# A change to a kernel

A Trainium2 kernel in raw Bass. Each change is traced through the code before it is run; then its result is given, and at the end why.

## The inputs

From the reference program:

~~~python
D_MODEL = 1024
BATCH = 1
SEQ = 256
DEPTH = 1
D_MIX = D_MODEL
ATT_HEADS = 8
ATT_HEAD_DIM = 64
ATT_WIDTH = ATT_HEADS * ATT_HEAD_DIM
DILATED_PATTERNS = ((128, 1), (512, 4), (2048, 16))
Q_BLOCK = 128
ROPE_THETA = 10000.0
GLA_HEADS = 4
GLA_KEY_DIM = 64
GLA_VAL_DIM = 128
GLA_KEY_WIDTH = GLA_HEADS * GLA_KEY_DIM
GLA_VAL_WIDTH = GLA_HEADS * GLA_VAL_DIM
GLA_GATE_RANK = 16
GLA_GATE_NORMALIZER = 16.0
GLA_CHUNK = 64
IN_SPLITS = (ATT_WIDTH, ATT_WIDTH, ATT_WIDTH, GLA_KEY_WIDTH, GLA_KEY_WIDTH,
             GLA_VAL_WIDTH, GLA_VAL_WIDTH, GLA_GATE_RANK)
D_IN = sum(IN_SPLITS)
N_EXPERTS = 32
TOP_K = 4
D_FF = D_MODEL
SWIGLU_LIMIT = 7.0
SWIGLU_ALPHA = 1.702
MOE_BLOCK = 128
NORM_EPS = 1e-6
N_MOD = 6
DN_HEADS = 4
DN_HEAD_DIM = 128
DN_WIDTH = DN_HEADS * DN_HEAD_DIM
DN_CONV = 4
DN_CHUNK = 64
MB_HEADS = 8
MB_HEAD_DIM = 64
MB_WIDTH = MB_HEADS * MB_HEAD_DIM
MB_BLOCK = 256
MB_TOPK = 3
MB_QCHUNK = 32
N_BRANCH = 2
DEPTH_3 = 2
CHUNK = 64
HGRN_BLOCK = 16
A_DK = 128
def setup_inputs(seed=0):
    out = dict(first_inputs(seed))
    for name, value in second_inputs(seed + 1).items():
        if name != "x":
            out[name + "_2"] = value
    for name, value in third_inputs(seed + 2).items():
        if name != "x":
            out[name + "_3"] = value
    return out
def setup_inputs(seed=0):
    import zlib
    import numpy as np
    out = dict(_drawn_inputs(seed))
    spreads = {}
    factors = {'b_gate': 2.745,
     'router_b': 2.98,
     'b_gate_up': 7.382,
     'b_down': 8.0,
     'g_post_ffn': 3.481,
     'g_pre_2': 5.869,
     'g_post_2': 8.0,
     'dn_norm_g_2': 8.0,
     'norm_mix_g_3': 6.987,
     'norm_ffn_g_3': 7.462,
     'hgrn_norm_g_3': 8.0,
     'odd_conv_b_3': 200.0,
     'odd_norm_g_3': 200.0,
     'ffn_conv_b_3': 8.0,
     'final_g_3': 21.263,
     'odd_conv_w_3': 3.844}
    for name, (base, spread) in spreads.items():
        noise = np.random.default_rng([zlib.crc32(name.encode()), seed]).standard_normal(out[name].shape)
        drawn = base * np.exp(spread * noise) if base else spread * noise
        out[name] = jnp.asarray(drawn.astype(out[name].dtype))
    for name, factor in factors.items():
        out[name] = (out[name] * factor).astype(out[name].dtype)
    return out
~~~

## The kernel

This version passes the check below. Parts that the changes do not touch are left out, as marked.

~~~python
from contextlib import ExitStack
import itertools
import numpy as np
import concourse.bass as bass
from concourse import mybir
ALU = mybir.AluOpType
ACT = mybir.ActivationFunctionType
F32 = mybir.dt.float32
U32 = mybir.dt.uint32
I32 = mybir.dt.int32
AX = mybir.AxisListType
ADD, SUB, MUL, MAX, MIN = ALU.add, ALU.subtract, ALU.mult, ALU.max, ALU.min
# ... lines 13 to 15 left out
E_N = 32
# ... lines 17 to 53 left out
    at, cols, n = {}, [], 0
    for name, v in c.items():
        v = np.ascontiguousarray(v, dtype=np.float32)
        at[name] = (n, n + v.shape[1])
        n += v.shape[1]
        cols.append(v)
    return at, np.concatenate(cols, axis=1)
# ... lines 61 to 78 left out
class Marks:
    def __init__(self, sems, known):
        self.first, self.known, self.made, self.gone, self.variant = sems[0], known, {}, {}, ""
    def __call__(self, *key):
        return (self.first, 1) if self.known is None else self.known.made[key]
    def number(self, *key):
        return 0 if self.known is None else self.known.made[key]
    def leavers(self, *key):
        return [] if self.known is None else self.known.gone[key]
class Tally:
    def __init__(self, sem, at):
        self.sem, self.at, self.n = sem, at, 0
# ... lines 91 to 99 left out
        self.at.made[key] = (self.sem, self.n)
    def leave(self, *key):
        left = self.at.gone.setdefault(key, [])
        if (self.sem, self.n) not in left:
            left.append((self.sem, self.n))
class Banks:
    def __init__(self, ps, at, lo=0, hi=8):
        self.ps, self.at, self.lo, self.n, self.k = ps, at, lo, hi - lo, 0
        self.user, self.held = [()] * (hi - lo), set()
    def take(self, e, *key, hold=False):
        while self.k % self.n in self.held:
            self.k += 1
        i = self.k % self.n
        self.k += 1
        due = {}
        for user in self.user[i]:
            for sem, n in self.at.leavers(*user):
                due[sem.name] = max(due.get(sem.name, (0, sem)), (n, sem), key=lambda d: d[0])
        for n, sem in due.values():
            e.wait_ge(sem, n)
        self.user[i] = (("bank",) + key,)
        self.at.made[("bank", self.at.variant) + key] = self.lo + i
        if hold:
            self.held.add(i)
        return self.ps[:, self.lo + i, :]
# ... lines 125 to 128 left out
class Ring:
    def __init__(self, slots, sems, at, n):
        self.slots, self.sems, self.at, self.k, self.turn = slots, sems, at, 0, list(range(n))
        self.user, self.uses = [None] * len(slots), [0] * len(slots)
# ... lines 133 to 137 left out
    def fetch(self, e, src, n, *key, first=None):
        i = self.turn[self.k % len(self.turn)]
        self.k += 1
        if self.user[i] is not None:
            for sem, v in self.at.leavers(*self.user[i]):
# ... lines 143 to 145 left out
        self.user[i] = ("w",) + key
# ... lines 147 to 286 left out
def build(nc, T, out):
    at_c, _ = const_table()
    with ExitStack() as ctx:
        m = memory(nc, ctx)
        ps = ctx.enter_context(nc.psum_tensor("ps", [128, 8, 512], F32))
# ... lines 292 to 304 left out
def programs(T, out, m, ps, sems, slots, at_c, at):
    pe, act, dve, pool = (Tally(sems[x], at) for x in (
        "psum_ready", "scalar_written", "vector_written", "gpsimd_written"))
    bank = Banks(ps, at)
# ... lines 309 to 311 left out
    def C(name, a=0, b=None):
        lo, hi = at_c[name]
        return CT[:, lo + a:(hi if b is None else lo + b)]
# ... lines 315 to 323 left out
    def own(e, tally):
        if tally.n:
            e.wait_ge(*tally.now)
    def end(tally, who, stage):
        tally.name("end", stage, who)
    def join(e, stage):
        for who in ENGINES:
            sem, n = at("end", stage, who)
# ... lines 332 to 466 left out
    ADA = []
    for l, (src, c0, ccol, kind, rest) in enumerate((
# ... lines 469 to 482 left out
        for j in range(2 if kind == "row" else 4):
            ADA.append((kind, src, c0 + 512 * j, ccol, j, rest, sum(1 for a in ADA if a[0] == "row") // 2))
    def ada_load(e, n):
        ring.load(e, ADA[n][1][:, ADA[n][2]:ADA[n][2] + 512], 1024, 512, "ada", n)
    def row_load_pool(e, n):
# ... lines 488 to 491 left out
        if gain is not None:
# ... lines 493 to 496 left out
    ROW_BEFORE, ROWS_LANDED, before, landed = {}, {}, None, 0
    for n, a in enumerate(ADA):
        if a[0] == "row":
            if a[4] == 0:
                ROW_BEFORE[n] = before
                landed += 16 if a[5][1] is None else 32
# ... lines 503 to 511 left out
    def ada_acc_dve(e, n, ks=range(8), lo=0):
# ... lines 513 to 515 left out
        if ks[0] == 0:
# ... lines 517 to 519 left out
            if BEFORE[n] is not None:
# ... lines 521 to 540 left out
    def ada_sum_pe(e, n):
        kind, _, _, _, j, rest, _ = ADA[n]
# ... lines 543 to 578 left out
    def ada_put_dve(e, n):
        kind, _, _, _, j, rest, _ = ADA[n]
        b = bank("ada", n)
        e.wait_ge(*at("ada summed", n))
        if kind == "cols":
            bias, g, slot = rest
# ... lines 585 to 617 left out
        _, gain, slot = rest
        o = GR[:, slot, 512 * j:512 * j + 512]
        if gain is not None:
# ... lines 621 to 649 left out
    def turned_act(e, tag, dst, n, scale=None, shift=None):
        for k in range(0, n, 4):
            e.wait_ge(*at(tag, "f", k))
            b = bank(tag, "f", k)
            for j in range(2):
                o, i = dst[:, k + j, :], b[:, j * 256:j * 256 + 256]
                if scale is None or scale(k + j) is None:
                    e.activation(o, i, ACT.Copy).then_inc(*act())
                elif shift is None:
# ... lines 659 to 663 left out
    def turned_dve(e, tag, dst, n, scale=None, shift=None):
        for k in range(2, n, 4):
            e.wait_ge(*at(tag, "f", k))
            b = bank(tag, "f", k)
            for j in range(2):
                o, i = dst[:, k + j, :], b[:, j * 256:j * 256 + 256]
                if scale is None or scale(k + j) is None:
                    e.tensor_copy(o, i).then_inc(*dve())
                elif shift is None:
# ... lines 673 to 685 left out
    def feats_pe(e, tag, wkey, w, n, HT, hook=None, after_=0):
        e.wait_ge(*at("w", *wkey))
        for j in range(0, n, 2):
            b = bank.take(e, tag, j)
            for i in range(2):
                ins = feat_pe(e, b[:, i * 256:i * 256 + 256], w, (j + i) * 128, 128, HT)
                if hook is not None and j + i == after_:
# ... lines 693 to 695 left out
    def first_feats_pe(e, stage, tag, wkey, HT, t, hook=None):
# ... lines 697 to 701 left out
        for j in (0, 2):
            b = bank(tag, j) if t else bank.take(e, tag, j, hold=True)
            for i in range(2):
# ... lines 705 to 710 left out
                if hook is not None and j + i == 2:
# ... lines 712 to 751 left out
    def out_pe(e, tag, parts, OT, hook=None, ready=None):
# ... lines 753 to 758 left out
        for hf, t, s in order:
# ... lines 760 to 764 left out
            if ready is not None and (hf, t) == (0, 0):
                ready(e, s)
            if hook is not None and (hf, t, s) == order[-1]:
# ... lines 768 to 874 left out
    def post_norm_dve(e, o, row, f, tag, slot, between=(), last=None, parts=((0, 0), (0, 1), (1, 0)), early=False):
# ... lines 876 to 883 left out
        if last is not None:
            last(e)
# ... lines 886 to 954 left out
    def attention_dve(e, tag, f, mask, PT, O, step=None):
        for t in range(2):
# ... lines 957 to 968 left out
            for h in range(0, 8, 2):
# ... lines 970 to 975 left out
                if step is not None:
# ... lines 977 to 989 left out
    def headnorm_dve(e, tag, src, nh, SQ, r, gate, O, left=()):
# ... lines 991 to 996 left out
        if left:
            dve.leave("bank", *left)
# ... lines 999 to 1031 left out
    def first_pool(e):
# ... lines 1033 to 1038 left out
        end(pool, "pool", "first")
# ... lines 1040 to 1086 left out
    def first_pe(e):
# ... lines 1088 to 1181 left out
        end(pe, "pe", "first")
# ... lines 1183 to 1191 left out
    def first_act(e):
        bb, la, qd, ki, ke = (flat3(x) for x in (F1.bb, F1.la, F1.qd, F1.ki, F1.ke))
        last = F1.bb[:, :, :].rearrange("p a (n c) -> p (a n) c", c=64)[:, :, 63]
# ... lines 1195 to 1207 left out
        e.activation(F1.al[:, :, :].rearrange("p a n -> p (a n)"), last, ACT.Exp, scale=1.0 / 16).then_inc(*act("al"))
# ... lines 1209 to 1227 left out
        end(act, "act", "first")
# ... lines 1229 to 1246 left out
    def first_dve(e):
# ... lines 1248 to 1338 left out
        post_norm_dve(e, "out1", 1, m.moe, "moe", 1, last=open_slots, parts=((0, 0), (1, 0)))
        end(dve, "dve", "first")
# ... lines 1341 to 1352 left out
    PAIRS = [("pair", p) for p in range(E_N // 2)]
    RESTS = [("rest", i) for i in range(E_N)]
# ... lines 1355 to 1357 left out
    gu_bank, bank2 = Banks(ps, at, 0, 4), Banks(ps, at, 4, 8)
# ... lines 1359 to 1362 left out
    def before(x, n=1):
        return (x[0], x[1] - n) if x[1] >= n else None
    def after(e, x, *what):
        if x is not None:
# ... lines 1367 to 1408 left out
    def gather_pe(e, x):
        e.wait_ge(*at(x, "pg"))
        for k in range(0, 8, 4):
            b = bank2.take(e, x, "xe", k)
# ... lines 1413 to 1417 left out
        b = bank2.take(e, x, "pgt")
# ... lines 1419 to 1434 left out
    def gate_up_pe(e, x, h, kh):
        es = members(x)
        n = 128 // len(es)
        if kh == 0:
            if h == 0:
                e.wait_ge(*at(x, "xe out"))
            for q in (2 * h, 2 * h + 1):
                gu_bank.take(e, x, "gu", q)
# ... lines 1443 to 1457 left out
    def clamped_dve(e, u, tally, x, key, to, bank_key):
        v = FM.T1[:, :].rearrange("p (n a) -> p n a", a=2)
        e.tensor_scalar(v[:, :, 0], u[:, :, 0], 7.0, None, MIN).then_inc(*tally(x, "min", *key))
        e.tensor_scalar(v[:, :, 1], u[:, :, 1], 7.0, -7.0, MIN, MAX).then_inc(*tally())
        if bank_key:
            tally.leave("bank", *bank_key)
        own(e, tally)
        e.scalar_tensor_tensor(out=v[:, :, 1], in0=v[:, :, 1], scalar=1.0, in1=v[:, :, 0], op0=ADD, op1=MUL).then_inc(*tally())
        e.wait_ge(*at(x, "sig", *key))
        own(e, tally)
        e.tensor_tensor(to.rearrange("s (j p) -> s p j", j=2), v[:, :, 1].rearrange("s (p j) -> s p j", j=2),
                        FM.T2[:, :].rearrange("s (p j) -> s p j", j=2), MUL).then_inc(*tally(x, "act", *key))
# ... lines 1470 to 1485 left out
    def expert_turn_pe(e, x, d):
        e.wait_ge(*at(x, "act", 2 * d + 1))
        b = bank2.take(e, x, "turned", d)
# ... lines 1489 to 1498 left out
    def down_pe(e, x, d, ks):
        es = members(x)
        n = 128 // len(es)
        if ks[0] == 0:
            if d == 0:
                for hf in range(2):
                    bank2.take(e, x, "down", hf, hold=True)
# ... lines 1506 to 1508 left out
        for hf in range(2):
# ... lines 1510 to 1515 left out
            if ks[-1] == 3 and d == 1:
                ins.then_inc(*pe(x, "down", hf))
                bank2.drop(x, "down", hf)
# ... lines 1519 to 1529 left out
    def scatter_pe(e, x):
        e.wait_ge(*at(x, "y"))
        e.wait_ge(*at(x, "pgt"))
        for t in range(2):
            for hf in range(2):
                b = gu_bank.take(e, x, "sc", t, hf)
                e.matmul(b, FM.PGT[:, side(x), cols(t)], Y_[:, hf * 512:hf * 512 + 512], start=True, stop=True,
                         skip_group_check=True).then_inc(*pe(x, "sc", t, hf))
        pe.name(x, "scattered")
    def scatter_dve(e, x, *key):
        tally = wide["dve"] if key else dve
        own(e, dve)
        own(e, wide["dve"])
        for t in range(2):
            for hf in range(2):
                o = FM.ACCM[:, t, hf * 512:hf * 512 + 512]
                e.wait_ge(*at(x, "sc", *key, t, hf))
                e.tensor_tensor(o, o, bank(x, "sc", *key, t, hf), ADD).then_inc(*tally(x, "acc"))
                tally.leave("bank", x, "sc", *key, t, hf)
# ... lines 1549 to 1562 left out
    def more_gather_pe(e, x, j):
        e.wait_ge(*at(x, "pg", j))
        b = bank2.take(e, x, "xe", j, 0)
# ... lines 1566 to 1570 left out
        b = bank2.take(e, x, "pgt", j)
# ... lines 1572 to 1583 left out
    def more_gate_up_pe(e, x, j, h):
        ex_, row = members(x)[j], slice(32 * j, 32 * j + 1)
        b = bank2.take(e, x, "gu", h, j)
# ... lines 1587 to 1607 left out
    def more_down_pe(e, x, j):
        ex_ = members(x)[j]
        e.wait_ge(*at(x, "act", 1, j))
        b = bank2.take(e, x, "turned", "more", j)
# ... lines 1612 to 1614 left out
        b = bank2.take(e, x, "down", "more", j)
# ... lines 1616 to 1627 left out
        for t in range(2):
            for hf in range(2):
                b, rows = bank2.take(e, x, "sc", j, t, hf), slice(64 * hf, 64 * hf + 64)
# ... lines 1631 to 1641 left out
    def more(e, x, over, who, part, *args):
        extra = wide[who]
        for j in range(2):
            n, users = extra.n, [list(b.user) for b in (gu_bank, bank2)]
# ... lines 1646 to 1651 left out
            if who == "pe":
                for b, user in zip((gu_bank, bank2), users):
                    b.user = [u + tuple(v for v in w if v not in u) for u, w in zip(user, b.user)]
# ... lines 1655 to 1673 left out
    def between_pe(e, p):
        if p:
            scatter_pe(e, PAIRS[p - 1])
        else:
            down_bias_pe(e)
        if p + 1 < len(PAIRS):
            gather_pe(e, PAIRS[p + 1])
    def pair_act(e, x):
# ... lines 1682 to 1687 left out
        if p + 1 < len(PAIRS):
            gather_act(e, PAIRS[p + 1])
# ... lines 1690 to 1698 left out
    def pair_dve(e, x):
        p = x[1]
        over = overs(e, x)
        e.wait_ge(*at(x, "pg turned"))
        more(e, x, over, "dve", more_gather_dve)
        if p + 1 < len(PAIRS):
            gather_dve(e, PAIRS[p + 1])
        gate_up_dve(e, x, 0)
        gate_up_dve(e, x, 1)
        more(e, x, over, "dve", more_gate_up_dve, 0)
        before_dve(e, p)
        gate_up_dve(e, x, 2)
        gate_up_dve(e, x, 3)
        more(e, x, over, "dve", more_gate_up_dve, 1)
        more(e, x, over, "dve", scatter_dve)
    def before_dve(e, p):
        if p:
            scatter_dve(e, PAIRS[p - 1])
        else:
            down_bias_dve(e)
    def down_bias_pe(e):
        e.wait_ge(*at("GT", "out"))
        for t in range(2):
            for hf in range(2):
                b = bank2.take(e, "BD", t, hf)
                e.matmul(b, FM.GT[:, cols(t)], FM.BD[:, hf * 512:hf * 512 + 512], start=True, stop=True,
                         skip_group_check=True).then_inc(*pe("BD", t, hf))
    def down_bias_dve(e):
        for t in range(2):
            for hf in range(2):
                e.wait_ge(*at("BD", t, hf))
                e.tensor_copy(FM.ACCM[:, t, hf * 512:hf * 512 + 512], bank("BD", t, hf)).then_inc(*dve())
                dve.leave("bank", "BD", t, hf)
    def rest_pe(e):
        for x in RESTS:
            gather_pe(e, x)
            for h in range(2):
                gate_up_pe(e, x, h, 0)
                gate_up_pe(e, x, h, 1)
            expert_turn_pe(e, x, 0)
            down_pe(e, x, 0, range(4))
            expert_turn_pe(e, x, 1)
            down_pe(e, x, 1, range(4))
            scatter_pe(e, x)
    def rest_act(e):
        for x in RESTS:
            bias_act(e, x)
            gather_act(e, x)
            for q in range(4):
                gate_up_act(e, x, q)
            for d in range(2):
                expert_turn_act(e, x, d)
            down_act(e, x)
    def rest_dve(e):
        for x in RESTS:
            after(e, before(x), "pg turned")
            gather_dve(e, x)
            for q in range(4):
                gate_up_dve(e, x, q)
            scatter_dve(e, x)
    def rest_pool(e):
        for x in RESTS:
            bias_pool(e, x)
# ... lines 1762 to 1772 stand in the diff
            taken.__exit__(None, None, None)
            with e.Else():
                for s, a, z in zip(slots, uses, ring.uses):
                    if z > a:
                        e.wait_ge(s, 16 * a)
                        e.sem_inc(s, 16 * (z - a))
            return
        join(e, "pairs")
        n, rows_ = tally.n, n_bias[0]
        body(e)
# ... lines 1783 to 1789 stand in the diff
                e.wait_ge(sems["bias_rows_landed"], rows_)
                e.sem_inc(sems["bias_rows_landed"], n_bias[0] - rows_)
    def moe_sync(e):
        ring.use(8)
        opened = {4: at("rows used"), 5: at("rows used"), 6: at("gla", "out", 1), 7: at("att1", "o", 1)}
        for x in PAIRS:
            pair_sync(e, x, opened)
        rest(e, rest_sync, None, "sync")
        ring.use(4)
    def router_load_pool(e):
        e.wait_ge(*at("att1", "s", 1, 1))
        e.dma_start(FM.RW[:, :, :], T["router_w"][0].rearrange("(p k) e -> p k e", k=8)).then_inc(sems["router_landed"], 16)
        e.dma_start(FM.RB[:, :], T["router_b"].broadcast_to([128, 32])).then_inc(sems["router_landed"], 16)
        e.wait_ge(*at("glo", 1))
        e.wait_ge(*at("hn1", 0, "in"))
        e.dma_start(FM.BD, T["b_down"][0]).then_inc(sems["router_landed"], 16)
    def moe_pool(e):
# ... lines 1807 to 1813 stand in the diff
        e.wait_ge(sems["router_landed"], 48)
        for t in range(2):
            e.wait_ge(*at("moe", "act", t))
            e.wait_ge(*at("moe", "dve", t))
            b = bank.take(e, "router", t)
            for k in range(8):
                ins = e.matmul(b[:, 0:32], FM.HT[:, k, cols(t)], FM.RW[:, k, :], start=k == 0, stop=k == 7, skip_group_check=True)
            ins.then_inc(*pe("router", t))
        ada_rows_sum_pe(e, 15)
        b = bank.take(e, "ranks")
        e.wait_ge(*at("chosen", 1))
        e.matmul(b[:, 0:32], C("SU"), FM.sl[:, 0, :], start=True, stop=True, skip_group_check=True)
        e.matmul(b[:, 32:64], ones, FM.sl[:, 0, :], start=True, stop=False, skip_group_check=True)
        e.matmul(b[:, 32:64], C("SU"), FM.sl[:, 1, :], start=False, stop=True, skip_group_check=True)
        e.matmul(b[:, 64:96], ones, FM.sl[:, 0, :], start=True, stop=False, skip_group_check=True)
        e.matmul(b[:, 64:96], ones, FM.sl[:, 1, :], start=False, stop=True, skip_group_check=True).then_inc(*pe("ranks"))
        b = bank.take(e, "GT")
        e.wait_ge(*at("gates"))
        for t in range(2):
            ins = e.transpose(b[0:32, cols(t)], FM.G[:, t, :], ident)
        ins.then_inc(*pe("GT"))
        gu_bank.user, bank2.user = bank.user[0:4], bank.user[4:8]
        gather_pe(e, PAIRS[0])
# ... lines 1837 to 1845 stand in the diff
        end(pe, "pe", "moe")
    def moe_act(e):
        for t in range(2):
            e.wait_ge(*at("chosen", t))
            e.activation(FM.w4[:, 3, :], FM.lg[:, t, :], ACT.Exp, bias=FM.c4[:, t, 1:2]).then_inc(*act("weights", t))
            e.wait_ge(*at("weighed", t))
        bias_act(e, PAIRS[0])
        e.wait_ge(*at("GT"))
        e.activation(FM.GT[:, :], bank("GT")[0:32, 0:256], ACT.Copy).then_inc(*act("GT", "out"))
        act.leave("bank", "GT")
        gather_act(e, PAIRS[0])
        e.wait_ge(*at("flags"))
        for x in PAIRS:
# ... lines 1859 to 1865 stand in the diff
        for t in range(2):
            for hf in range(2):
                squares_act(e, 32, t, hf, FM.ACCM[:, t, half_of(hf)], FM.A1[:, 0:512], "experts", "root", t)
            if t == 0:
                x_squares_act(e, m.second, "second", 0)
        norm_put_act(e, m.second, "second", 2, 0, 1)
        x_squares_act(e, m.second, "second", 1)
        norm_put_act(e, m.second, "second", 2, 1, 0)
        end(act, "act", "moe")
    def moe_dve(e):
        lg, G, rk, sl, m8, w4, c4 = FM.lg, FM.G, FM.rk, FM.sl, FM.m8, FM.w4, FM.c4
        gt, eq, cs, x = (w4[:, i, :] for i in range(4))
        e.wait_ge(sems["router_landed"], 48)
        ada_part_dve(e, 15)
        for t in range(2):
            e.wait_ge(*at("router", t))
            own(e, dve)
            e.tensor_tensor(lg[:, t, :], bank("router", t)[:, 0:32], FM.RB[:, :], ADD).then_inc(*dve())
            dve.leave("bank", "router", t)
            own(e, dve)
            e.max(m8[:, t, :], lg[:, t, :]).then_inc(*dve())
            own(e, dve)
            e.tensor_scalar(gt, lg[:, t, :], m8[:, t, 3:4], None, ALU.is_gt).then_inc(*dve())
            e.tensor_scalar(eq, lg[:, t, :], m8[:, t, 3:4], None, ALU.is_equal).then_inc(*dve())
            own(e, dve)
            e.tensor_reduce(c4[:, t, 0:1], gt, AX.X, ADD).then_inc(*dve())
            e.tensor_tensor_scan(cs, C("ones", 0, 32), eq, 0.0, MUL, ADD).then_inc(*dve())
            own(e, dve)
            e.tensor_scalar(cs, cs, c4[:, t, 0:1], 4.5, ADD, ALU.is_lt).then_inc(*dve())
            own(e, dve)
            e.tensor_tensor(cs, cs, eq, MUL).then_inc(*dve())
            own(e, dve)
            e.tensor_tensor(sl[:, t, :], cs, gt, ADD).then_inc(*dve())
            e.tensor_scalar(c4[:, t, 1:2], m8[:, t, 0:1], -1.0, None, MUL).then_inc(*dve("chosen", t))
        for t in range(2):
            e.wait_ge(*at("weights", t))
            own(e, dve)
            e.tensor_tensor_reduce(G[:, t, :], x, sl[:, t, :], 1.0, 0.0, MUL, ADD, c4[:, t, 2:3]).then_inc(*dve("weighed", t))
            own(e, dve)
            e.reciprocal(c4[:, t, 3:4], c4[:, t, 2:3]).then_inc(*dve())
            own(e, dve)
            e.tensor_scalar(G[:, t, :], G[:, t, :], c4[:, t, 3:4], None, MUL).then_inc(*dve("gates"))
        e.wait_ge(*at("ranks"))
        b = bank("ranks")
        for t in range(2):
            own(e, dve)
            e.scalar_tensor_tensor(out=rk[:, t, :], in0=b[:, 32 * t:32 * t + 32], scalar=1.0, in1=sl[:, t, :], op0=ADD,
                                   op1=MUL).then_inc(*dve())
            own(e, dve)
            e.tensor_scalar(rk[:, t, :], rk[:, t, :], -1.0, None, ADD).then_inc(*dve())
        gather_dve(e, PAIRS[0])
        mx = FM.mxc
        e.tensor_scalar(mx[:, 0:32], b[:, 64:96], 64.5, None, ALU.is_gt).then_inc(*dve())
        e.tensor_reduce(mx[:, 33:34], b[:, 64:96], AX.X, MAX).then_inc(*dve())
        dve.leave("bank", "ranks")
        own(e, dve)
        e.tensor_scalar(mx[:, 32:33], mx[:, 33:34], 128.5, None, ALU.is_gt).then_inc(*dve())
        own(e, dve)
        e.tensor_copy(FM.flag[:, :], mx[:, 0:33]).then_inc(*dve("flags"))
        ada_put_dve(e, 15)
# ... lines 1926 to 1934 stand in the diff
        e.tensor_tensor(FM.XN[:, 1, :], FM.ACCM[:, 1, :], GR[:, 0, :], MUL).then_inc(*dve())
        scale_dve(e, m.second, "second", 0)
        own(e, dve)
        post_x_dve(e, "experts", FM, "second", 1)
        norm_put_dve(e, m.second, "second", 2, 0, 0)
        scale_dve(e, m.second, "second", 1)
        norm_put_dve(e, m.second, "second", 2, 1, 1)
        end(dve, "dve", "moe")
    F2 = m.second
    wi2 = T["w_in_2"][0]
    SG = [GR[:, g:g + 2, :].rearrange("p b (j t) -> p b j t", j=4) for g in (0, 3)]
    SQ2 = F2.XN[:, 1, :]
    PT2 = F2.XN[:, 1, :].rearrange("p (h n) -> p h n", h=4)
    qT2, kT2, vT2 = F2.CO[:, 0:4, :], F2.CO[:, 4:8, :], F2.CO[:, 8:12, :]
    S2 = [F2.zm[:, n % 2, :] for n in range(4)]
    W5, W6 = ([F2.XN[:, t, h * 512:h * 512 + 512] for t in range(2)] for h in range(2))
    def conv_out(g):
        return F2.CO[:, 4 * g:4 * g + 4, :].rearrange("p j t -> p (j t)")
    def out_sync(e, tag, src, parts):
        for hf in range(2):
            for s, (rows, k0) in enumerate(parts):
                ring.load(e, src[k0 * 128:k0 * 128 + rows, hf * 512:hf * 512 + 512], rows, 512, tag, hf, s)
    def tables_again(e):
        for sem, v in at.leavers(*ring.user[6]):
            e.wait_ge(sem, v)
        e.dma_start(CT[:, KEPT:], T["consts"][:, KEPT:]).then_inc(sems["tables_landed"], 16)
        e.dma_start(m.SEL, T["sel"]).then_inc(sems["tables_landed"], 16)
    def second_sync(e):
        for n, (c, width, name) in enumerate(((0, 512, "cv0"), (512, 512, "cv1"), (1024, 512, "cv2"), (1536, 520, "zd"),
                                              (2056, 512, "qm"), (2568, 512, "km"), (3080, 512, "vm"), (3592, 512, "zm"))):
            if n:
                ada_load(e, 16 + n)
            ring.load(e, wi2[:, c:c + width], 1024, width, name)
            if n == 0:
                ada_load(e, 16)
            if n == 1:
                tables_again(e)
        for hf in range(2):
            for br in range(2):
                c = 4104 + 1024 * br + 512 * hf
                ring.load(e, wi2[:, c:c + 512], 1024, 512, "sg", 2 * hf + br)
                ada_load(e, 24 + 2 * hf + br)
        for n, i in enumerate((1, 3, 0, 2)):
            src = (T["w_proj_dn_2"][0], T["w_proj_mb_2"][0])[i % 2]
            ring.load(e, src[:, 512 * (i // 2):512 * (i // 2) + 512], 512, 512, "proj", i)
            if n < 2:
                ada_load(e, 28 + n)
        out_sync(e, "out2", T["w_out_2"][0], ((1024, 0),))
    def second_pool(e):
        e.dma_start(F2.AD[:, 0:4], T["a_log_2"].broadcast_to([128, 4])).then_inc(sems["decay_landed"], 16)
        e.dma_start(F2.AD[:, 4:8], T["dt_bias_2"].broadcast_to([128, 4])).then_inc(sems["decay_landed"], 16)
        ada_step_pool(e, 16)
        for stage in ("second a", "second"):
            end(pool, "pool", stage)
    def sg_piece_pe(e, s):
        if s < 16:
            i, j = s // 4, s % 4
            if j == 0:
                e.wait_ge(*at("w", "sg", i))
            b = bank.take(e, "sg", s)
# ... lines 1995 to 1997 left out
    def sg_piece_act(e, s, func=ACT.Copy):
        if 1 <= s < 17:
            i, j = (s - 1) // 4, (s - 1) % 4
            e.wait_ge(*at("sg", s - 1))
            e.activation(SG[i // 2][:, i % 2, j, :], bank("sg", s - 1)[:, 0:256], func).then_inc(*act("sg", "out"))
            act.leave("bank", "sg", s - 1)
    def merge_act(e, hf, br, n):
        sg = SG[hf][:, br, 0:n, :]
        e.activation(sg, sg, ACT.Sigmoid).then_inc(*act())
    def turn_heads_pe(e, name, t, c0):
        b = bank.take(e, name, t)
        for k in range(4):
            ins = e.transpose(b[:, cols(k)], F2.O[:, t, c0 + k * 128:c0 + k * 128 + 128], ident)
        ins.then_inc(*pe(name, t))
    def turn_heads_act(e, name, t, k0, scale=1.0):
        e.wait_ge(*at(name, t))
        e.activation(F2.OT[:, k0:k0 + 4, cols(t)], bank(name, t).rearrange("p (k q) -> p k q", k=4), ACT.Copy,
                     scale=scale).then_inc(*act(name, "out"))
        act.leave("bank", name, t)
    def proj_piece_pe(e, i, j):
        if j == 0:
            e.wait_ge(*at("w", "proj", i))
        b = bank.take(e, "proj piece", i, j)
        feat_pe(e, b[:, 0:256], ring.tile(512, 512, "proj", i), j * 128, 128, F2.OT[:, 4:8, :]).then_inc(*pe("proj piece", i, j))
        if j == 3:
            pe.leave("w", "proj", i)
    def proj_piece_dve(e, i, j):
        e.wait_ge(*at("proj piece", i, j))
        to = SG[i // 2][:, 1, j, :]
        e.tensor_tensor(to, bank("proj piece", i, j)[:, 0:256], to, MUL).then_inc(*dve())
        dve.leave("bank", "proj piece", i, j)
    def unit_pe(e, g):
        e.wait_ge(*at("unit", g, "square"))
        for i in range(2):
            b = bank.take(e, "unit", g, i)
            e.matmul(b, ones, SQ2[:, 512 * i:512 * i + 512], start=True, stop=True, skip_group_check=True).then_inc(
                *pe("unit", g, i))
    def unit_act(e, g):
        e.wait_ge(*at("unit", g, 1))
        for i in range(2):
            e.activation(SQ2[:, 512 * i:512 * i + 512], bank("unit", g, i), ACT.Ln, bias=EPSC[:, :]).then_inc(*act())
            act.leave("bank", "unit", g, i)
        own(e, act)
        e.activation(SQ2[:, :], SQ2[:, :], ACT.Exp, scale=-0.5).then_inc(*act("unit", g, "root"))
    def unit_dve(e, g):
        e.wait_ge(*at("unit", g, "root"))
        own(e, dve)
        e.scalar_tensor_tensor(out=conv_out(g), in0=conv_out(g), scalar=float(128 ** -0.5) if g == 0 else 1.0, in1=SQ2[:, :],
                               op0=MUL, op1=MUL).then_inc(*dve("unit", g))
    def square_act(e, g):
        e.activation(SQ2[:, :], conv_out(g), ACT.Square).then_inc(*act("unit", g, "square"))
    def by_heads_pe(e, b, lhs, rhs):
        for hd in range(4):
            ins = e.matmul(b[:, HC[hd]], lhs(hd), rhs(hd), start=True, stop=True, skip_group_check=True)
        return ins
    def inverse_pe(e, t, s):
        p, tok = F2.per[t], cols(t)
        W = (W5[t], W6[t])
        if s == 0:
            b, b2 = bank.take(e, "dr", t), bank.take(e, "db", t)
            e.wait_ge(*at("d in", t))
            e.matmul(b, ones, W5[t], start=True, stop=True, skip_group_check=True)
            e.matmul(b2, ones, W6[t], start=True, stop=True, skip_group_check=True).then_inc(*pe("dr", t))
        if s == 1:
            bk, bq = bank.take(e, "dk", t), bank.take(e, "dq", t)
            by_heads_pe(e, bk, lambda hd: kT2[:, hd, tok], lambda hd: kT2[:, hd, tok])
            by_heads_pe(e, bq, lambda hd: kT2[:, hd, tok], lambda hd: qT2[:, hd, tok]).then_inc(*pe("dkq", t))
        if s == 2:
            b = bank.take(e, "dU", t)
            e.wait_ge(*at("U", t, 0))
            for hd in range(4):
                ins = e.transpose(b[:, HC[hd]], p.U[:, HC[hd]], ident)
            ins.then_inc(*pe("dU", t))
            b, b2 = bank.take(e, "dkt", t), bank.take(e, "dvt", t)
            for hd in range(4):
                e.transpose(b[:, HC[hd]], kT2[:, hd, tok], ident)
            for hd in range(4):
                ins = e.transpose(b2[:, HC[hd]], vT2[:, hd, tok], ident)
            ins.then_inc(*pe("dkv", t))
        if 3 <= s < 13 and s % 2:
            i = (s - 3) // 2
            b = bank.take(e, "dw", t, i)
            e.wait_ge(*at("left", t, i))
            e.wait_ge(*at("T", t, i))
            by_heads_pe(e, b, lambda hd: W[i % 2][:, HC[hd]], lambda hd: p.T[:, HC[hd]]).then_inc(*pe("dw", t, i))
        if 4 <= s < 13 and s % 2 == 0:
            i = (s - 4) // 2
            if i:
                e.wait_ge(*at("U", t, i))
            if i < 4:
                b2 = bank.take(e, "dT", t, i)
                e.wait_ge(*at("dY", t, i))
                by_heads_pe(e, b2, lambda hd: p.U[:, HC[hd]], lambda hd: p.Y[:, HC[hd]]).then_inc(*pe("dT", t, i))
            b = bank.take(e, "dV", t, i)
            if i == 4:
                e.wait_ge(*at("dY", t, i))
            by_heads_pe(e, b, lambda hd: p.Y[:, HC[hd]], lambda hd: p.U[:, HC[hd]]).then_inc(*pe("dV", t, i))
        if s == 13:
            b = bank.take(e, "dwT", t)
            e.wait_ge(*at("U", t, 5))
            by_heads_pe(e, b, lambda hd: p.kb[:, HC[hd]], lambda hd: p.U[:, HC[hd]]).then_inc(*pe("dwT", t))
            b = bank.take(e, "du", t)
            by_heads_pe(e, b, lambda hd: p.U[:, HC[hd]], lambda hd: p.vb[:, HC[hd]]).then_inc(*pe("du", t))
    def inverse_act(e, t, s):
        p = F2.per[t]
        if s == 1:
            e.wait_ge(*at("dr", t))
            e.activation(p.eR[:, :], bank("dr", t), ACT.Exp).then_inc(*act("eR", t))
            e.wait_ge(*at("d diff", t))
            e.activation(W5[t], W5[t], ACT.Exp).then_inc(*act("d exp", t))
        if s == 2:
            e.wait_ge(*at("dU", t))
            e.activation(p.T[:, :], bank("dU", t), ACT.Copy).then_inc(*act("T", t, 0))
            act.leave("bank", "dU", t)
        if 3 <= s < 13 and s % 2:
            i = (s - 3) // 2
            e.wait_ge(*at("dw", t, i))
            e.activation(p.Y[:, :], bank("dw", t, i), ACT.Copy).then_inc(*act("dY", t, i))
            act.leave("bank", "dw", t, i)
        if s == 13:
            e.wait_ge(*at("dwT", t))
            e.activation(p.wT[:, :], bank("dwT", t), ACT.Copy).then_inc(*act("wT", t))
            act.leave("bank", "dwT", t)
            e.wait_ge(*at("du", t))
            e.activation(p.vb[:, :], bank("du", t), ACT.Copy).then_inc(*act("u", t))
            act.leave("bank", "du", t)
    def inverse_dve(e, t, s):
        p, tok = F2.per[t], cols(t)
        W = (W5[t], W6[t])
        def left(i):
            if i >= 2:
                e.wait_ge(*at("dw", t, i - 2))
            own(e, dve)
            e.tensor_tensor(heads(W[i % 2], 4), heads(p.aT[:, :], 4), bc(C(f"H{2 << i}"), 4), MUL).then_inc(*dve("left", t, i))
        if s == 0:
            e.tensor_tensor(heads(W5[t], 4), bc(C("U64"), 4), ex(F2.BG[:, t, 4:8], 128), MUL).then_inc(*dve())
            e.tensor_tensor(heads(W6[t], 4), bc(ident, 4), ex(F2.BG[:, t, 0:4], 128), MUL).then_inc(*dve("d in", t))
        if s == 1:
            e.wait_ge(*at("dr", t))
            e.wait_ge(*at("eR", t))
            e.tensor_tensor(heads(W5[t], 4), heads(bank("dr", t), 4), ex(F2.GC[:, t, 0, :], 128), SUB).then_inc(*dve())
            dve.leave("bank", "dr", t)
            own(e, dve)
            e.tensor_scalar(W5[t], W5[t], 0.0, None, MIN).then_inc(*dve("d diff", t))
            e.tensor_tensor(heads(W6[t], 4), heads(bank("db", t), 4), bc(C("SU64"), 4), MUL).then_inc(*dve())
            dve.leave("bank", "db", t)
            own(e, dve)
            e.wait_ge(*at("dkq", t))
            e.tensor_tensor(W6[t], bank("dk", t), W6[t], MUL).then_inc(*dve())
            dve.leave("bank", "dk", t)
            own(e, dve)
            e.tensor_tensor(heads(p.Y[:, :], 4), heads(W6[t], 4), bc(C("H1"), 4), MUL).then_inc(*dve())
        if s == 2:
            e.wait_ge(*at("d exp", t))
            own(e, dve)
            e.tensor_tensor(p.Y[:, :], p.Y[:, :], W5[t], MUL).then_inc(*dve())
            own(e, dve)
            e.tensor_tensor(heads(p.U[:, :], 4), bc(ident, 4), heads(p.Y[:, :], 4), SUB).then_inc(*dve("U", t, 0))
            e.tensor_tensor(p.aT[:, :], W6[t], W5[t], MUL).then_inc(*dve())
        if s == 3:
            own(e, dve)
            e.tensor_tensor(heads(W5[t], 4), heads(W5[t], 4), bc(C("U64"), 4), MUL).then_inc(*dve())
            own(e, dve)
            e.tensor_tensor(p.qk[:, :], bank("dq", t), W5[t], MUL).then_inc(*dve())
            dve.leave("bank", "dq", t)
            e.wait_ge(*at("dkv", t))
            e.tensor_tensor(heads(p.kb, 4), heads(bank("dkt", t), 4), ex(F2.GC[:, t, 1, :], 128), MUL).then_inc(*dve())
            e.tensor_tensor(heads(p.kg[:, :], 4), heads(bank("dkt", t), 4), ex(F2.GC[:, t, 2, :], 128), MUL).then_inc(*dve())
            dve.leave("bank", "dkt", t)
            e.tensor_tensor(heads(p.vb[:, :], 4), heads(bank("dvt", t), 4), ex(F2.BG[:, t, 0:4], 128), MUL).then_inc(*dve())
            dve.leave("bank", "dvt", t)
            left(0)
        if 3 <= s < 13 and s % 2:
            i = (s - 3) // 2
            if i < 4:
                left(i + 1)
        if 4 <= s < 13 and s % 2 == 0:
            i = (s - 4) // 2
            if i < 4:
                e.wait_ge(*at("dT", t, i))
                e.tensor_tensor(p.T[:, :], p.T[:, :], bank("dT", t, i), SUB).then_inc(*dve("T", t, i + 1))
                dve.leave("bank", "dT", t, i)
            e.wait_ge(*at("dV", t, i))
            e.tensor_tensor(p.U[:, :], p.U[:, :], bank("dV", t, i), SUB).then_inc(*dve("U", t, i + 1))
            dve.leave("bank", "dV", t, i)
        if s == 13:
            own(e, dve)
            e.tensor_tensor(heads(p.qg[:, :], 4), qT2[:, :, tok], heads(p.eR[:, :], 4), MUL).then_inc(*dve("qg", t))
    def new_state_pe(e, n):
        t, rw = n // 2, slice(64 * (n % 2), 64 * (n % 2) + 64)
        p = F2.per[t]
        v = p.vn if n else p.vb
        e.wait_ge(*(at("vn", n) if n else at("u", 0)))
        b = bank.take(e, "dS", n)
        by_heads_pe(e, b, lambda hd: p.kg[rw, HC[hd]], lambda hd: v[rw, HC[hd]]).then_inc(*pe("dS", n))
    def by_state_pe(e, n):
        t, c0 = n // 2, 64 * (n % 2)
        p, rw = F2.per[t], slice(c0, c0 + 64)
        e.wait_ge(*at("wT", t))
        e.wait_ge(*at("S2", n))
        b = bank.take(e, "dn", n)
        for hd in range(4):
            ins = e.matmul(b[rw, HC[hd]], p.wT[:, hd * 128 + c0:hd * 128 + c0 + 64], S2[n][:, HC[hd]], start=True, stop=True,
                           skip_group_check=True)
        ins.then_inc(*pe("dn", n))
    def chunk_out_pe(e, n):
        t, c0 = n // 2, 64 * (n % 2)
        p, rw = F2.per[t], slice(c0, c0 + 64)
        v = p.vn if n else p.vb
        if n % 2 == 0:
            bank.take(e, "do", t, hold=True)
            if t:
                bank.drop("do", 0)
            e.wait_ge(*at("qg", t))
        if n:
            e.wait_ge(*at("vn", n))
        bo = bank("do", t)
        for hd in range(4):
            cc = slice(hd * 128 + c0, hd * 128 + c0 + 64)
            if n:
                e.matmul(bo[rw, HC[hd]], p.qg[:, cc], S2[n][:, HC[hd]], start=True, stop=False, skip_group_check=True)
            ins = e.matmul(bo[rw, HC[hd]], p.qk[rw, cc], v[rw, HC[hd]], start=n == 0, stop=True, skip_group_check=True)
        ins.then_inc(*pe("do", n))
        if n == 3:
            bank.drop("do", 1)
    def recurrence_pe(e):
        new_state_pe(e, 0)
        chunk_out_pe(e, 0)
        proj_piece_pe(e, 1, 1)
        by_state_pe(e, 1)
        proj_piece_pe(e, 1, 2)
        new_state_pe(e, 1)
        chunk_out_pe(e, 1)
        by_state_pe(e, 2)
        proj_piece_pe(e, 1, 3)
# ... lines 2233 to 2241 left out
    def second_pe(e):
# ... lines 2243 to 2271 left out
        end(pe, "pe", "second a")
# ... lines 2273 to 2314 left out
        end(pe, "pe", "second")
    def second_act(e):
# ... lines 2317 to 2351 left out
        end(act, "act", "second a")
# ... lines 2353 to 2376 left out
        end(act, "act", "second")
    def headnorm2_dve(e, t):
        headnorm_dve(e, ("hn2", t), bank("do", t), 4, SQ2[:, 0:512], st[:, 44 + 4 * t:48 + 4 * t], F2.zd[:, t, :],
                     F2.O[:, t, 0:512], left=("do", t))
# ... lines 2381 to 2425 left out
    def second_dve(e):
# ... lines 2427 to 2474 left out
        end(dve, "dve", "second a")
# ... lines 2476 to 2515 left out
        end(dve, "dve", "second")
# ... lines 2517 to 2529 left out
    def even_pool(e):
# ... lines 2531 to 2541 left out
        end(pool, "pool", "even")
# ... lines 2543 to 2566 left out
    def even_pe(e):
# ... lines 2568 to 2592 left out
        for hd in range(4):
# ... lines 2594 to 2599 left out
        for hd in range(4):
# ... lines 2601 to 2604 left out
        by_heads_pe(e, b, lambda hd: FE.KT[:, HC[hd]], lambda hd: FE.ia[:, 0, HC[hd]]).then_inc(*pe("eS0"))
# ... lines 2606 to 2615 left out
        for hd in range(4):
# ... lines 2617 to 2622 left out
        for hd in range(4):
# ... lines 2624 to 2633 left out
        end(pe, "pe", "even")
    def even_act(e):
# ... lines 2636 to 2657 left out
        for hd in range(4):
# ... lines 2659 to 2681 left out
        for hd in range(4):
# ... lines 2683 to 2687 left out
        end(act, "act", "even")
    def even_dve(e):
# ... lines 2690 to 2735 left out
        for t in range(2):
            headnorm_dve(e, ("hne", t), bank("eo", t), 4, FE.XN[:, 1, 512:1024], st[:, 44 + 4 * t:48 + 4 * t], FE.ga[:, t, :],
                         FE.O[:, t, :], left=("eo", t))
        for hd in range(4):
# ... lines 2740 to 2748 left out
        end(dve, "dve", "even")
# ... lines 2750 to 2760 left out
    def ffn_pe(e, layer):
# ... lines 2762 to 2779 left out
        end(pe, "pe", tag)
    def ffn_act(e, layer):
# ... lines 2782 to 2792 left out
        end(act, "act", tag)
    def ffn_dve(e, layer, grslot):
# ... lines 2795 to 2828 left out
        end(dve, "dve", tag)
# ... lines 2830 to 2842 left out
    def odd_pool(e):
# ... lines 2844 to 2847 left out
        end(pool, "pool", "odd")
# ... lines 2849 to 2881 left out
    def odd_pe(e):
# ... lines 2883 to 2944 left out
        end(pe, "pe", "odd")
# ... lines 2946 to 2955 left out
    def odd_act(e):
# ... lines 2957 to 2995 left out
        end(act, "act", "odd")
# ... lines 2997 to 3006 left out
    def odd_dve(e):
# ... lines 3008 to 3081 left out
        end(dve, "dve", "odd")
# ... lines 3083 to 3151 left out
    def gpsimd(e):
# ... lines 3153 to 3163 left out
        end(pool, "pool", "ffn0")
# ... lines 3165 to 3196 left out
~~~

## The check

Each version is built for the chip and then run in the instruction-level simulator with its race detector on. The run must end, and the outputs must be finite and agree with the reference within bounds. A version can fail by a data race, a semaphore race, a deadlock, NaN or inf, wrong values, a read of memory that it has not written, or a refusal by the build. The simulator fills memory that was never written with NaN and refuses most reads of bytes that still belong to an earlier tile.

## Change 1, to the kernel above

~~~diff
--- before.py
+++ after.py
@@ -1762,11 +1762,17 @@
     def rest_sync(e):
         for x in RESTS:
             pair_sync(e, x)
-    def rest(e, body, tally, who):
+    def rest(e, body, tally, who, last=None):
         e.wait_ge(*at("flags"))
         flag = e.value_load(FM.flag[0:1, 32:33], min_val=0, max_val=1)
+        before_last = 0 if tally is None else tally.n
+        banks = gu_bank.k, list(gu_bank.user)
         taken = e.If(flag == 1)
         taken.__enter__()
+        if last is not None:
+            last(e, PAIRS[-1])
+        if tally is not None:
+            end(tally, who, "pairs")
         if tally is None:
             uses = list(ring.uses)
             body(e)
@@ -1783,7 +1789,12 @@
         end(tally, who, "rest")
         join(e, "rest")
         taken.__exit__(None, None, None)
+        after_rest, after_banks = tally.n, (gu_bank.k, gu_bank.user)
         with e.Else():
+            tally.n, (gu_bank.k, gu_bank.user) = before_last, banks
+            if last is not None:
+                last(e, PAIRS[-1])
+            tally.n, (gu_bank.k, gu_bank.user) = after_rest, after_banks
             e.wait_ge(tally.sem, n)
             e.sem_inc(tally.sem, tally.n - n)
             if who == "act":
@@ -1807,7 +1818,6 @@
         e.wait_ge(*at(PAIRS[0], "pg"))
         for x in PAIRS:
             bias_pool(e, x)
-        end(pool, "pool", "pairs")
         rest(e, rest_pool, pool, "pool")
         end(pool, "pool", "moe")
     def moe_pe(e):
@@ -1837,9 +1847,7 @@
         e.wait_ge(*at("flags"))
         for x in PAIRS:
             pair_pe(e, x)
-        scatter_pe(e, PAIRS[-1])
-        end(pe, "pe", "pairs")
-        rest(e, rest_pe, pe, "pe")
+        rest(e, rest_pe, pe, "pe", scatter_pe)
         bank.user = list(gu_bank.user) + list(bank2.user)
         norm_turn_pe(e, m.second, "second", 0)
         enter_pe(e, m.second, "second", ("cv", 0), ("cv0",))
@@ -1859,7 +1867,6 @@
             pair_act(e, x)
             if x[1] + 1 < len(PAIRS):
                 bias_act(e, PAIRS[x[1] + 1])
-        end(act, "act", "pairs")
         rest(e, rest_act, act, "act")
         root_table_act(e)
         e.wait_ge(*at("end", "rest", "dve"))
@@ -1926,9 +1933,7 @@
         e.wait_ge(*at("flags"))
         for x in PAIRS:
             pair_dve(e, x)
-        scatter_dve(e, PAIRS[-1])
-        end(dve, "dve", "pairs")
-        rest(e, rest_dve, dve, "dve")
+        rest(e, rest_dve, dve, "dve", scatter_dve)
         e.tensor_tensor(FM.XN[:, 0, :], FM.ACCM[:, 0, :], GR[:, 0, :], MUL).then_inc(*dve())
         own(e, dve)
         post_x_dve(e, "experts", FM, "second", 0)
@@ -2059,9 +2064,8 @@
             e.matmul(b, ones, W5[t], start=True, stop=True, skip_group_check=True)
             e.matmul(b2, ones, W6[t], start=True, stop=True, skip_group_check=True).then_inc(*pe("dr", t))
         if s == 1:
-            bk, bq = bank.take(e, "dk", t), bank.take(e, "dq", t)
-            by_heads_pe(e, bk, lambda hd: kT2[:, hd, tok], lambda hd: kT2[:, hd, tok])
-            by_heads_pe(e, bq, lambda hd: kT2[:, hd, tok], lambda hd: qT2[:, hd, tok]).then_inc(*pe("dkq", t))
+            b = bank.take(e, "dk", t)
+            by_heads_pe(e, b, lambda hd: kT2[:, hd, tok], lambda hd: kT2[:, hd, tok]).then_inc(*pe("dk", t))
         if s == 2:
             b = bank.take(e, "dU", t)
             e.wait_ge(*at("U", t, 0))
@@ -2074,6 +2078,8 @@
             for hd in range(4):
                 ins = e.transpose(b2[:, HC[hd]], vT2[:, hd, tok], ident)
             ins.then_inc(*pe("dkv", t))
+            b = bank.take(e, "dq", t)
+            by_heads_pe(e, b, lambda hd: kT2[:, hd, tok], lambda hd: qT2[:, hd, tok]).then_inc(*pe("dq", t))
         if 3 <= s < 13 and s % 2:
             i = (s - 3) // 2
             b = bank.take(e, "dw", t, i)
@@ -2142,7 +2148,7 @@
             e.tensor_tensor(heads(W6[t], 4), heads(bank("db", t), 4), bc(C("SU64"), 4), MUL).then_inc(*dve())
             dve.leave("bank", "db", t)
             own(e, dve)
-            e.wait_ge(*at("dkq", t))
+            e.wait_ge(*at("dk", t))
             e.tensor_tensor(W6[t], bank("dk", t), W6[t], MUL).then_inc(*dve())
             dve.leave("bank", "dk", t)
             own(e, dve)
@@ -2157,16 +2163,17 @@
         if s == 3:
             own(e, dve)
             e.tensor_tensor(heads(W5[t], 4), heads(W5[t], 4), bc(C("U64"), 4), MUL).then_inc(*dve())
+            e.wait_ge(*at("dq", t))
             own(e, dve)
             e.tensor_tensor(p.qk[:, :], bank("dq", t), W5[t], MUL).then_inc(*dve())
             dve.leave("bank", "dq", t)
+            left(0)
             e.wait_ge(*at("dkv", t))
             e.tensor_tensor(heads(p.kb, 4), heads(bank("dkt", t), 4), ex(F2.GC[:, t, 1, :], 128), MUL).then_inc(*dve())
             e.tensor_tensor(heads(p.kg[:, :], 4), heads(bank("dkt", t), 4), ex(F2.GC[:, t, 2, :], 128), MUL).then_inc(*dve())
             dve.leave("bank", "dkt", t)
             e.tensor_tensor(heads(p.vb[:, :], 4), heads(bank("dvt", t), 4), ex(F2.BG[:, t, 0:4], 128), MUL).then_inc(*dve())
             dve.leave("bank", "dvt", t)
-            left(0)
         if 3 <= s < 13 and s % 2:
             i = (s - 3) // 2
             if i < 4:
~~~

### Trace

1. Hunks in order. (a) `rest` gains `last`; it saves `before_last` and `banks`, and inside the `If` runs `last(e, PAIRS[-1])` and `end(tally, who, "pairs")`. (b) The `Else` rewinds `tally.n`, `gu_bank.k` and `gu_bank.user`, runs `last`, then restores them. (c) Pool drops its own `end`. (d) PE drops the final scatter and `end`, passing `scatter_pe`. (e) Act drops `end`. (f) DVE passes `scatter_dve`. (g) PE step 1 makes only "dk"; (h) step 2 makes "dq" after "dkv". (i) DVE step 1 waits on "dk". (j) DVE step 3 waits on "dq" and moves `left(0)` ahead of the kb/kg/vb writes. PSUM banks, XN halves W5/W6 and ACCM are touched.

2. Does the taken branch keep its counts? Put PE's count at P on entry. `scatter_pe` has four matmuls, each `.then_inc(*pe(x, "sc", t, hf))`, so the count is P+4, and `pe.name(x, "scattered")` adds nothing. `end` then names P+4, `join(e, "pairs")` follows, and `n, rows_ = tally.n, ...` gives n = P+4. The old order gave the same numbers. The rest body writes `Y_` and the `gu_bank` banks only after every engine passes the join, whose PE mark includes the scatter.

3. Does the `Else` reach n? It sets `tally.n` to P and issues the four matmuls, so the marks "sc" (0,0) to (1,1) get P+1 to P+4 again, identical to the taken branch. The counter is then put to `after_rest`, and `e.wait_ge(tally.sem, n)` waits for P+4, met by those real increments; `sem_inc(tally.n - n)` supplies the rest. For DVE, D+1 to D+4 come from the four adds. For act and pool `last` is None, so n equals the entry count and the wait is met by earlier work. No count is short.

4. Are the scatter's banks equal in both branches? `banks` holds `gu_bank.k` and a list copy. With k = K, the taken branch uses banks K%4 to (K+3)%4, all four of 0 to 3, with no held bank printed for `gu_bank`. The rewind starts again at K, so `at.made[("bank", ...)]` gets the same indices and DVE's `bank(x, "sc", t, hf)` reads the right one. The list mutated in `Else` is the copy; `after_banks` keeps the taken branch's list object, and `gu_bank.user` points back to it. The scatter takes nothing from `bank2`, so not rewinding that is harmless. Its waits use the leavers of the last gate-up users, which are the users in the copy.

5. Can a leaver be recorded twice? `leave` appends only `if (self.sem, self.n) not in left`, and both branches give the same (sem, n), so no second, larger wait arises. After the `If`, PE adopts users from the rest body; their leave counts are at most `after_rest`, which the `sem_inc` reaches.

6. Could a wait be met by the wrong increment in `Else`? DVE waits for PE up to P+4; PE's bulk `sem_inc` comes after its own wait for P+4. PE waits for act or DVE marks at or below their entry counts; the bulk increments of those engines come after their n. The bulk addition therefore cannot stand in for a real increment. Nor does DVE wait on PE in a circle: PE's scatter waits for "y", "pgt" and gate-up leavers, all issued before `rest`. Every engine evaluates the same `FM.flag`, loaded after "flags".

7. Is ACCM complete before `FM.XN[:, 0, :]` reads it? On `Else`, `e.wait_ge(tally.sem, n)` stands after the four adds on DVE, so they have completed. On the taken path the rest end and join stand there. Inside `scatter_dve`, `own(e, dve)` orders the previous accumulation; `dve.n` is D there in both branches, and `own(e, wide["dve"])` sees a tally the printed rest body does not raise.

8. Sync: `tally` is None, so `before_last` is 0, no `end` is named, and the early `return` path with its ring increments is unchanged.

9. Step 1 and 2 on PE. "dk" is now signalled alone; DVE waits `at("dk", t)` before reading that bank, and "dk" is named by `pe("dk", t)`. "dq" is named by `pe("dq", t)` after "dkv", and DVE waits on it before `p.qk`. No printed line still asks for "dkq"; left-out lines cannot be checked. Each `by_heads_pe` call writes four disjoint column blocks with one start/stop matmul each, so nothing accumulates over a cleared bit.

10. Do operands of dq survive the delay? dq reads `kT2` and `qT2` while DVE may write `p.U` and `p.aT` and act writes `p.T`. `qT2[:, :, tok]` is read later still, by qg at s = 13, so it must be live through these writes. `kT2` was already read by the dkt transposes at that same stage. For each t, kb, kg and vb are written after DVE's waits on both dq and dkv of that t, so an overlay of those on that t's columns of `kT2` stays ordered; their placement is left out.

11. Bank rotation. Suppose both t advance together and no other takes intervene: dr0 0, db0 1, dr1 2, db1 3, dk0 4, dk1 5, dU0 6, dkt0 7, dvt0 0, dq0 1, dU1 2, dkt1 3, dvt1 4, dq1 5, dw0 6, dw1 7. dvt0 and dq0 need dr0 and db0 left, at DVE step 1; dvt1 and dq1 need dk0 and dk1, also step 1; dw1 needs dkt0, left at DVE step 3 after dq0 and dkv0, already issued. Then dT0 at bank 0 needs dvt0, and dV0 at bank 1 needs dq0. No take depends on a later PE instruction. The real interleaving in `second_pe` is left out, but the number of takes per t is unchanged, so later rotation starts at the same place unless a hidden hold skips.

12. `left(0)` early: it calls `own(e, dve)` and then overwrites W5. The last reader of W5 is the qk multiply just above, on DVE, covered by that own; act's exp on W5 was waited through "d exp". It reads `p.aT` from step 2, covered too. PE's dw 0 can now run before kb, kg and vb are written; it reads only W5 and `p.T`. Act's dY 0 overwrites `p.Y`, whose DVE readers in step 2 precede `left(0)`. `left(1)` writes W6, last read for aT, after another own.

13. Who still needs kb, kg, vb? dwT and du wait for "U", t, 5, a much later DVE count, so both writes are included. kg is read by `new_state_pe` after "u" or "vn", later again. The qk operand has one PSUM input, within the Trainium skill's PSUM page rule of at most one PSUM tensor input per VectorE instruction.

14. Weighing. No printed line leads to a fault. The riskiest new access is DVE's post-branch read of ACCM after the scatter moved into `Else`; it is closed by `e.wait_ge(tally.sem, n)` with n counting the scatter. The delayed dq read is closed by `e.wait_ge(*at("dq", t))`. What remains is hidden interleaving in the second stage. The forecast is a pass.

Verdict before the run: it passes the check (chance of passing: 86 in 100).

### Result

The version passed the check.

## Why change 1 passed

A near version deadlocked:

~~~text
DeadlockException: Deadlock detected!
simulate(): machine quiescent with 38 timeline(s) still parked — deadlock:
  core 0 I-11204: parked on SemWait { wait: SyncWait { sync_type: semaphore, id: 102, ant_name: Some("vector_written"), wait_mode: sem_ge_imm, wait_value: Some(1599), wait_reg: None }, receive_overhead_ns: 29 }
  core 0 I-17907: parked on SemWait { wait: SyncWait { sync_type: semaphore, id: 102, ant_name: Some("vector_written"), wait_mode: sem_ge_imm, wait_value: Some(1602), wait_reg: None }, receive_overhead_ns: 8 }
[cut]
~~~

From that version to this one (the hunks that bear on the fault; 5 others are left out):

~~~diff
--- before.py
+++ after.py
@@ -1767,5 +1767,5 @@
         flag = e.value_load(FM.flag[0:1, 32:33], min_val=0, max_val=1)
         before_last = 0 if tally is None else tally.n
-        banks = bank2.k, list(bank2.user)
+        banks = gu_bank.k, list(gu_bank.user)
         taken = e.If(flag == 1)
         taken.__enter__()
@@ -1790,10 +1790,10 @@
         join(e, "rest")
         taken.__exit__(None, None, None)
-        after_rest, after_banks = tally.n, (bank2.k, bank2.user)
+        after_rest, after_banks = tally.n, (gu_bank.k, gu_bank.user)
         with e.Else():
-            tally.n, (bank2.k, bank2.user) = before_last, banks
+            tally.n, (gu_bank.k, gu_bank.user) = before_last, banks
             if last is not None:
                 last(e, PAIRS[-1])
-            tally.n, (bank2.k, bank2.user) = after_rest, after_banks
+            tally.n, (gu_bank.k, gu_bank.user) = after_rest, after_banks
             e.wait_ge(tally.sem, n)
             e.sem_inc(tally.sem, tally.n - n)
~~~

The weak place is the bookkeeping of `scatter_pe` in the `Else`. It takes its banks from `gu_bank`, and by then the taken branch has been traced, so that pool's users are the scatters of `("rest", 31)`. `banks = gu_bank.k, list(gu_bank.user)`, saved before the `If`, and the rewind `tally.n, (gu_bank.k, gu_bank.user) = before_last, banks` restore the users of the paired phase, whose leave counts are met before the branch.

The near version saved and rewound `bank2`, from which this scatter takes nothing. Its `Else` scatter therefore waits for DVE's leave counts of the untaken rest phase. DVE reaches those only with `sem_inc`, after its own adds, which wait for PE's "sc" marks: a cycle.

The message fits. Four adds end the last rest expert, so 1599 is likely its first add, and 1602 its fourth, which is also `end(tally, who, "rest")`. That I-11204 is PE's scatter and I-17907 a waiter on the rest end is likely; the message names neither line. The 5 other hunks are not printed; if they are this change's dk/dq lines, the old form of those lines stands in the kernel above, which passed, so they would not explain the deadlock. The rule comes from the code: a branch may wait only on counts that its own path reaches, before the branch or in it, without first needing what the waiting arm has still to signal.

On a chip. No chip run of this version is shown, and a pass in the simulator leaves that open.

The trace in hindsight. The forecast was right. Step 4 decided it: the copy is taken before `last`, and the scatter takes from `gu_bank`, so its waits name earlier users. Steps 3 and 6 complete the argument on counts. Step 4's "the last gate-up users" rests on the left-out `pair_pe`; `pair_dve` has the previous pair's scatter between quarters 1 and 2, so two of the four users may be that scatter's, and step 6's "gate-up leavers" has the same limit. Either kind leaves before the branch. Step 11 rests on an assumed interleaving. Step 14 ranked the ACCM read as riskiest, although the near version broke at the bank rewind. The pass settles the second-stage rotation doubt for this run in the simulator; the taken branch on other inputs is not run.

To carry over. When work moves into both arms of a branch that is traced twice, check that the counter and the very bank pool used there are rewound to their state before the branch, so that no arm waits on increments of the other.
